# A change to a kernel

A Trainium2 kernel in Tile. Each change is traced through the code before it is run; then its result is given, and at the end why.

## The inputs

From the reference program:

~~~python
D_MODEL = 1024
BATCH = 1
SEQ = 256
DEPTH = 2
GRID_W = 64
CTX_LEN = 256
WIN_H = 8
WIN_W = 16
HD_A = 64
H_A = D_MODEL // 2 // HD_A
H_B = 4
DV_B = D_MODEL // 2 // H_B
DK_B = DV_B // 2
MLSTM_CHUNK = 64
HD_C = 128
H_C = D_MODEL // HD_C
KV_C = max(H_C // 4, 1)
Q_BLOCK = 128
ROPE_THETA = 10000.0
N_EXPERTS = 16
N_GROUPS = 4
EXP_PER_GROUP = N_EXPERTS // N_GROUPS
TOP_K = 2
D_FF_EXPERT = D_MODEL // 2
N_EVEN = (DEPTH + 1) // 2
N_ODD = DEPTH // 2
D_MIX = H_A * HD_A + H_B * DV_B
SIZES_EVEN = (H_A * HD_A, H_A * HD_A, H_A * HD_A,
              H_B * DK_B, H_B * DK_B, H_B * DV_B, H_B * DV_B, 4 * H_B)
D_IN_EVEN = sum(SIZES_EVEN)
SIZES_ODD = (H_C * HD_C, KV_C * HD_C, KV_C * HD_C)
D_IN_ODD = sum(SIZES_ODD)
EPS = 1e-6
NEG_BIG = -1e30
N_HEADS = 8
HEAD_DIM = 128
N_KV_HEADS = 2
ROPE_FRACTION_DIV = 4
ROPE_THETA_2 = 500000.0
IDX_HEADS = 8
IDX_DIM = 64
TOPK_MAX = 256
CONF_WIDTH = D_MODEL
CONF_KERNEL = 31
SC_WIDTH = D_MODEL
SC_KERNEL = 3
FFN_DIM = 2816
def setup_inputs(seed=0):
    out = dict(first_inputs(seed))
    for name, value in second_inputs(seed + 1).items():
        if name != "x":
            out[name + "_2"] = value
    return out
def setup_inputs(seed=0):
    import zlib
    import numpy as np
    out = dict(_drawn_inputs(seed))
    spreads = {}
    factors = {'na_q_norm_g': 8.0,
     'na_k_norm_g': 7.615,
     'na_rpb': 8.0,
     'gqa_q_norm_g': 5.25,
     'gqa_k_norm_g': 5.199,
     'q_norm_g_2': 5.98,
     'k_norm_g_2': 5.862,
     'conf_conv_b_2': 4.98,
     'conf_ln_b_2': 8.0,
     'ffn_conv_b_2': 4.958}
    for name, (base, spread) in spreads.items():
        noise = np.random.default_rng([zlib.crc32(name.encode()), seed]).standard_normal(out[name].shape)
        drawn = base * np.exp(spread * noise) if base else spread * noise
        out[name] = __import__('jax').numpy.asarray(drawn.astype(out[name].dtype))
    for name, factor in factors.items():
        out[name] = (out[name] * factor).astype(out[name].dtype)
    return out
~~~

## The kernel

This version passes the check below. Parts that the changes do not touch are left out, as marked.

~~~python
from contextlib import ExitStack
import numpy as np
import concourse.bass as bass
import concourse.tile as tile
from concourse import mybir
F32 = mybir.dt.float32
F32R = mybir.dt.float32r
BF = mybir.dt.bfloat16
I32 = mybir.dt.int32
AF = mybir.ActivationFunctionType
ALU = mybir.AluOpType
AX = mybir.AxisListType
PSUM = bass.MemoryType.PSUM
P = 128
D = 1024
KD = D // P
# ... lines 17 to 19 left out
class Core:
    def __init__(self, tc, ctx, ins):
        self.tc, self.nc, self.ins = tc, tc.nc, ins
        nc = self.nc
        pool = lambda name, bufs, **kw: ctx.enter_context(tc.tile_pool(name=name, bufs=bufs, **kw))
        self.held = []
        self.splits = []
        self.between = None
# ... lines 28 to 39 left out
        self.ident = c.tile([P, P], F32, name="ident")
# ... lines 41 to 46 left out
        for L in range(2):
# ... lines 48 to 52 left out
    def acc(self, name="acc"):
        return self.acc_p.tile([P, 512], F32, name=name, tag="acc")
    def ps(self, name="ps"):
        return self.ps_p.tile([P, 512], F32, name=name, tag="ps")
    def raw(self, more=None):
        self.turn = (self.turn + 1) % (self.RAW + (self.MORE if more else 0))
        if self.turn < self.RAW:
            return self.raw_p.tile([P, 2, 512], F32, name="raw", tag="raw")
        return more.tile([P, 2, 512], F32, name="rawm", tag="rawm", bufs=self.MORE)
    def load(self, src, n):
        raw = self.raw()
        self.nc.sync.dma_start(raw[:, :, :n], src.rearrange("(k p) n -> p k n", p=P))
        return raw
    def split_w(self, raw, n=512):
        nc = self.nc
        h = self.wh_p.tile([P, 2, 512], F32R, name="wh", tag="wh")
# ... lines 69 to 87 left out
    def lin_tok(self, x, w, n, tiles, outs, raws=None):
# ... lines 89 to 94 left out
    def lin_feat(self, x, w, n, T, out, t0=0, raws=None):
        nk = w.shape[0] // P
        for k0, h, l in self.chunks(w, n, raws):
            for j in range(n // P):
                o, first = out(j)
# ... lines 100 to 120 left out
    def split(self, h, l, src, scale=None):
        nc = self.nc
        if scale is None:
            nc.scalar.copy(h, src)
            nc.vector.tensor_tensor(l, src, h, op=ALU.subtract)
        else:
            nc.scalar.activation(h, src, AF.Copy, scale=scale)
            return nc.vector.scalar_tensor_tensor(l, src, scale, h, op0=ALU.mult, op1=ALU.subtract)
    def transpose(self, out, in_):
        n = in_.partition_size() if hasattr(in_, "partition_size") else in_.shape[0]
        self.nc.tensor.transpose(out, in_, self.ident[:n, :n])
    def rsqrt_small(self, out, ms, n):
        self.nc.gpsimd.tensor_tensor(out, ms, self.mhalf[:, :n], op=ALU.pow)
class Stats:
# ... lines 135 to 140 left out
    def gather(self, x, i=0, place=None):
# ... lines 142 to 144 left out
        last = nc.scalar.activation(sq.rearrange("p (n w) -> p n w", w=256), x, AF.Square)
# ... lines 146 to 151 left out
    def settle(self):
# ... lines 153 to 155 left out
        for i, sq in self.sq.items():
            half = sq[:, :256]
            if sq.shape[1] > 256:
                last = nc.vector.tensor_tensor(half, half, sq[:, 256:], op=ALU.add)
# ... lines 160 to 200 left out
NF = FF // P
# ... lines 202 to 204 left out
    at, n = {}, 0
    for name, w in (("n1", 8), ("cw", 8 * TAPS), ("cb", 8), ("lg", 8), ("lb", 8), ("sw", 24), ("n2", 8), ("qk", 2),
                    ("fw", 3 * 2 * NF), ("fb", 2 * NF)):
        at[name] = (n, w)
# ... lines 209 to 219 left out
def block2_layer(c, L, x, xs, w, st, out=None):
    nc, tc = c.nc, c.tc
    T = 256
    at, ncol = cols2()
# ... lines 224 to 240 left out
                t = s.tile([P, T], F32, name="nt", tag="nt", bufs=3)
# ... lines 242 to 247 left out
        c.between = lambda: next(steps, None)
    def finish(steps):
        c.between = None
        for _ in steps:
            pass
    with ExitStack() as ctx:
# ... lines 254 to 267 left out
        def conv_in(j):
            first = j == 0
# ... lines 270 to 349 left out
        ps = c.ps()
# ... lines 351 to 471 left out
        oh, ol = c.pair2()
# ... lines 473 to 515 left out
                t_ = s.tile([P, T], F32, name="nt", tag="nt", bufs=3)
                nc.vector.scalar_tensor_tensor(t_, conf[:, k, :], g("lg", k), r, op0=ALU.mult, op1=ALU.mult)
# ... lines 518 to 539 left out
    with ExitStack() as ctx:
# ... lines 541 to 543 left out
        fh = s.tile([P, NF, T], F32R, name="fh")
        fl = s.tile([P, NF, T], F32R, name="fl")
        def conv(ps, dst, f0, first):
            u = s.tile([P, 2, T + 2], F32, name="u", tag="u", bufs=2)
            nc.gpsimd.memset(u[:, :, :2], 0.0)
            if first:
# ... lines 550 to 553 left out
            for i in range(2):
                f = f0 + i
                nc.scalar.activation(dst[:, i, :], ps[:, i, :], AF.Identity, bias=g("fb", f), scale=g("fw", 3 * f + 2))
# ... lines 557 to 559 left out
        for j0 in range(0, NF, 4):
# ... lines 561 to 563 left out
            first = j0 == 0
            if first:
                stepwise(steps)
            ba = c.lin_feat2(xs if first else h, w["w_up"][:, c0:c0 + n], n)
            for b in range(n // 256):
                t_ = s.tile([P, 2, T], F32, name="ga", tag="ga", bufs=4)
                conv(ba[b], t_, j0 + 2 * b, first)
                gs.append(t_)
            ba = c.lin_feat2(xs if first else h, w["w_up"][:, FF + c0:FF + c0 + n], n)
            if first:
                finish(steps)
            for b in range(n // 256):
                va = s.tile([P, 2, T], F32, name="va", tag="va", bufs=2)
                conv(ba[b], va, NF + j0 + 2 * b, first)
# ... lines 578 to 581 left out
                c.split(fh[:, k:k + 2, :], fl[:, k:k + 2, :], th)
        if out is not None:
            xt = to_token_major(c, s, x)
            for j in range(2):
                cols = slice(j * 512, j * 512 + 512)
                ba = [c.acc(), c.acc()]
                c.lin_tok((fh, fl), w["w_down"][:, cols], 512, (0, 1), ba)
                for t in range(2):
                    nc.vector.tensor_tensor(xt[t][:, cols], xt[t][:, cols], ba[t], op=ALU.add)
                    nc.sync.dma_start(out[t * P:(t + 1) * P, cols], xt[t][:, cols])
            return None, None
        st, xs = Stats(c), c.pair2()
        for j in range(2):
            ba = c.lin_feat2((fh, fl), w["w_down"][:, j * 512:(j + 1) * 512], 512)
            for b in range(2):
                k = 4 * j + 2 * b
                nc.vector.tensor_tensor(x[:, k:k + 2, :], x[:, k:k + 2, :], ba[b], op=ALU.add)
                scaled(c, xs, x, c.n1[:, L + 1, :], (k, k + 1))
                (st.gather_later if j else st.gather)(x[:, k:k + 2, :])
    return xs, st
def block2_consts(c, pool):
    nc = c.nc
    c.const2 = pool
    part = lambda n: pool.tile([P, KD, 256], F32R, name=n, tag=n)
    c.pair2 = lambda: (part("bh"), part("bl"))
    bh = part("bh")
# ... lines 608 to 611 left out
    return bh, part("bl")
def to_feature_major(c, xt, x, st, i0):
    nc = c.nc
    for t in range(2):
        for j in range(2):
            ps = c.ps()
            for i in range(4):
                c.transpose(ps[:, i * P:(i + 1) * P], xt[:, t, (4 * j + i) * P:(4 * j + i + 1) * P])
# ... lines 620 to 622 left out
def to_token_major(c, pool, x):
    nc = c.nc
    out = []
    for t in range(2):
        xt = pool.tile([P, D], F32, name=f"xt{t}")
        for j in range(2):
# ... lines 629 to 631 left out
            nc.vector.tensor_copy(xt[:, 4 * j * P:(4 * j + 4) * P], ps)
        out.append(xt)
# ... lines 634 to 647 left out
class Mods:
    def __init__(self, c, L):
        self.c, self.L = c, L
        self.m = c.b1.tile([P, 48, 2], F32, name=f"mod{L}")
        self.b = c.b1.tile([P, 48], F32, name=f"adab{L}")
        c.nc.sync.dma_start(self.b, c.ins[f"adab_{L}"])
    def part(self, sc, bank, slots=()):
        c, nc = self.c, self.c.nc
        w = c.ins["ada_w"][self.L]
        o = bank()
        for k in range(KD):
# ... lines 659 to 662 left out
            for g in range(4):
                nc.tensor.matmul(o[32 * g:32 * g + 32, :], c.cs[:, k, :], raw[g // 2][:, g % 2, :], start=k == 0,
                                 stop=k == KD - 1, skip_group_check=True)
            if k < KD - 1:
                yield
        row = c.const.tile([P, 512], F32, name="adarow", tag="sq", bufs=3)
        nc.scalar.copy(row, o)
        pt = c.ps("adat")
        for j in range(4):
            c.transpose(pt[:, j * P:(j + 1) * P], row[:, j * P:(j + 1) * P])
        src = pt.rearrange("p (j g r) -> p g j r", g=4, r=32)[:, :, :, 0:2]
        dst = self.m[:, 16 * sc:16 * sc + 16, :].rearrange("p (g j) r -> p g j r", g=4)
        bias = self.b[:, 16 * sc:16 * sc + 16].rearrange("p (g j) -> p g j", g=4)
        for r in range(2):
            nc.vector.tensor_tensor(dst[:, :, :, r], src[:, :, :, r], bias, op=ALU.add)
# ... lines 678 to 680 left out
    def scale(self, name, i, gain):
        nc = self.c.nc
        a = self.c.b1.tile([P, KD, 2], F32, name=f"{name}{self.L}")
# ... lines 684 to 687 left out
def modulate(c, s, segs, A, mods, shift, put, ring=None):
    for k in range(KD):
        for i, (x, r, rstd) in enumerate(segs):
            if ring is None:
                t = s.tile([P, 256], F32, name="nt", tag="nt", bufs=3)
            else:
                t = ring[:, (k * len(segs) + i) % ring.shape[1], :]
            ins = c.nc.vector.scalar_tensor_tensor(t, x[:, k, :], A[:, k, r:r + 1], rstd, op0=ALU.mult, op1=ALU.mult)
            put(i, k, t, mods.col(shift, k, r))
    return ins.ins
def modulate_split(c, s, segs, A, mods, h):
    nc = c.nc
    def put(i, k, t, b):
        hv, lv = (v[:, k, 256 * i:256 * i + 256] for v in h)
        nc.scalar.activation(hv, t, AF.Identity, bias=b)
        nc.vector.scalar_tensor_tensor(lv, t, b, hv, op0=ALU.add, op1=ALU.subtract)
    modulate(c, s, segs, A, mods, 0, put)
def modulate_normed(c, s, segs, A, mods, h):
    nc = c.nc
    for k, (xn, r, t0) in ((k, seg) for k in range(KD) for seg in segs):
        hv, lv = (v[:, k, t0:t0 + 256] for v in h)
        a, b = A[:, k, r:r + 1], mods.col(0, k, r)
        nc.scalar.activation(hv, xn[:, k, :], AF.Identity, bias=b, scale=a)
        t = s.tile([P, 256], F32, name="nt", tag="nt", bufs=2)
        nc.vector.tensor_scalar(t, xn[:, k, :], a, b, op0=ALU.mult, op1=ALU.add)
        nc.vector.tensor_tensor(lv, t, hv, op=ALU.subtract)
def softmax_rows(c, s, pr, ps, n, scale=None):
# ... lines 715 to 720 left out
    nc.scalar.activation(pr[:, :n], ps[:, :n], AF.Exp, bias=mx, scale=1.0 if scale is None else scale, accum_out=sm)
    nc.vector.reciprocal(sm, sm)
    nc.vector.tensor_scalar(pr[:, :n], pr[:, :n], sm, None, op0=ALU.mult)
def even_mixer(c, s, h, nMr, gq, xl, xc, mods, ada):
    nc, ins = c.nc, c.ins
    W = ins["even_w_in"]
    c.between = lambda: ada(1)
# ... lines 728 to 738 left out
    banks = [c.acc() for _ in range(4)]
# ... lines 740 to 745 left out
    c.split(wgh, wgl, wg)
    o = c.acc()
# ... lines 748 to 750 left out
    nc.scalar.activation(G, o, AF.Identity, bias=cst[:, 2:3])
    ps = c.ps()
# ... lines 753 to 758 left out
    for o, c0 in ((pi, 0), (pf, 64)):
        for p in range(4):
            nc.tensor.matmul(o[0:32, p * P:(p + 1) * P], Gt[:, p, c0:c0 + 32], c.ident, start=True, stop=True,
                             skip_group_check=True)
            nc.tensor.matmul(o[32:64, p * P:(p + 1) * P], Gt[:, order[p], c0 + 32:c0 + 64], rev, start=True,
                             stop=True, skip_group_check=True)
# ... lines 765 to 770 left out
    nc.scalar.activation(e1, e1, AF.Ln, bias=c.ones[:R, 0:1])
# ... lines 772 to 784 left out
    for p in range(4):
        xq = t2((P, 3, R))
        ps = c.ps()
        for i in range(3):
            nc.tensor.transpose(ps[:, i * R:(i + 1) * R], q3[i][:, p * P:(p + 1) * P], c.ident[:R, :R])
# ... lines 790 to 793 left out
    ps = c.ps()
# ... lines 795 to 799 left out
    banks = [c.acc() for _ in range(4)]
# ... lines 801 to 812 left out
    for dst, c0, gain in ((qaT, 0, gqs), (kaT, 512, cst[:, 1:2])):
        banks = [c.acc() for _ in range(4)]
# ... lines 815 to 818 left out
        for t in range(4):
# ... lines 820 to 827 left out
            nc.vector.tensor_tensor(qn, qn, m.unsqueeze(2).to_broadcast((P, 8, 64)), op=ALU.mult)
            qns.append(qn)
        late = dst, qns, gain
    va = s.tile([P, 4, 512], F32, name="va", tag="va")
    banks = [c.acc() for _ in range(4)]
# ... lines 833 to 838 left out
    for hd in range(4):
        ada(2)
        r0 = 64 * (hd % 2)
        if hd % 2 == 0:
            qs, ks = (s.tile([P, 2, 512], F32R, name=n, tag="t4", bufs=3) for n in ("mqs", "mks"))
            for v, j in ((qs, hd // 2), (ks, 2 + hd // 2)):
                c.split(v[:, 0, :], v[:, 1, :], mqk[:, j, :])
        qT, kT = qs[r0:r0 + 64], ks[r0:r0 + 64]
        nb = []
        for d in range(2):
            b = c.ps()
            nc.tensor.matmul(b, c.ident[:8, 4 * d + hd:4 * d + hd + 1].to_broadcast((8, P)), nMr, start=True, stop=True)
            nb.append(b)
        PT = {}
        for jt in range(4):
            i0 = 0 if jt < 2 else 256
            S = c.acc()
            c.mm3(S[:, i0:], [kT[:, a, jt * P:(jt + 1) * P] for a in (0, 1)], [qT[:, a, i0:] for a in (0, 1)], True, True)
            for d in range(2):
# ... lines 858 to 862 left out
                bias = gq[:, jt, 0, 4 * d + hd:4 * d + hd + 1]
                dg = slice(jt * P, (jt + 1) * P)
                nc.vector.tensor_tensor(E[:, dg], nb[d][:, dg], tri[:, d, :], op=ALU.add)
                nc.scalar.activation(E[:, dg], E[:, dg], AF.Exp, bias=bias)
                for a, b in rest:
                    nc.scalar.activation(E[:, a:b], nb[d][:, a:b], AF.Exp, bias=bias)
# ... lines 869 to 873 left out
        for it in range(4):
            num = c.acc()
            for d in range(2):
                js = need[d][it]
                for j in js:
                    p0 = it * P - (0 if j < 2 else 256)
                    nc.tensor.matmul(num[:, 129 * d:129 * d + 129], PT[d, j][:, p0:p0 + P], mv[:, j, hd, :],
# ... lines 881 to 883 left out
            nc.vector.scalar_tensor_tensor(dn, nv[:, :, 128], -1.0, gq[:, it, 2, hd:hd + 5:4], op0=ALU.mult,
# ... lines 885 to 887 left out
            hv = hm[:, it, hd, :]
# ... lines 889 to 891 left out
    banks = [c.acc() for _ in range(4)]
# ... lines 893 to 898 left out
    for t in range(4):
# ... lines 900 to 906 left out
        for hd in range(4):
            nc.vector.scalar_tensor_tensor(y[:, hd, :], hm[:, t, hd, :], m[:, hd:hd + 1], mg_g[:, hd * P:(hd + 1) * P],
# ... lines 909 to 911 left out
        ps = c.ps()
        for j in range(4):
            c.transpose(ps[:, j * P:(j + 1) * P], y[:, j, :])
        c.split(cat[0][:, 4:8, t * P:(t + 1) * P], cat[1][:, 4:8, t * P:(t + 1) * P],
                ps.rearrange("p (j q) -> p j q", q=P), scale=0.5)
    for hp in range(4):
        ada(1)
        qk = s.tile([P, 4, 512], F32R, name="naqk", tag=("mv", "hm")[hp % 2])
        for i, v in enumerate((qaT, kaT)):
            c.split(qk[:, 2 * i, :], qk[:, 2 * i + 1, :], v[:, hp, :])
        for seg in (1, 0):
            nk = 4 if seg else 2
            po = c.ps()
            for i in range(2):
                hd = 2 * hp + i
                r0 = 64 * i
                if seg:
                    bias = t2((P, 2, 256), "nab")
                    nc.sync.dma_start(bias, ins["e_rpb"][hd])
                pT = t4((P, 4, 2, P), "pT")
                for tq in range(2):
                    q0 = 256 * seg + tq * P
                    ps = c.acc()
                    c.mm3(ps[:, :nk * P], [qk[r0:r0 + 64, a, q0:q0 + P] for a in (0, 1)],
                          [qk[r0:r0 + 64, a, :nk * P] for a in (2, 3)], True, True)
                    if seg:
                        nc.vector.tensor_tensor(ps[:, 256:], ps[:, 256:], bias[:, tq, :], op=ALU.add)
# ... lines 939 to 944 left out
                for b in range(nk):
                    nc.tensor.matmul(po[r0:r0 + 64, :256], va[:, b, hd * 64:hd * 64 + 64],
                                     pT[:, b].rearrange("p t q -> p (t q)"), start=b == 0, stop=b == nk - 1,
                                     skip_group_check=True)
            t0 = 256 * seg
            c.split(cat[0][:, hp, t0:t0 + 256], cat[1][:, hp, t0:t0 + 256], po[:, :256])
    c.between = None
    ada(upto=24)
    st = Stats(c)
    for j in range(2):
        banks = [c.acc() for _ in range(4)]
        c.lin_feat(cat, ins["even_w_out"][:, j * 512:(j + 1) * 512], 512, 512, lambda i: (banks[i], True))
        for i in range(4):
            k = 4 * j + i
            for x, r, t0 in ((xc, 1, 0), (xl, 0, 256)):
                nc.vector.scalar_tensor_tensor(x[:, k, :], banks[i][:, t0:t0 + 256], mods.col(2, k, r), x[:, k, :],
# ... lines 961 to 963 left out
NE, FE = 16, 512
LATE = 2
AHEAD = 5
def rest_of_experts(c, s, L, segs, mods, hd, oh, wk, pk, overi, nt):
    nc, tc, ins = c.nc, c.tc, c.ins
    T = nt * P
    w1, w3, w2 = (ins[n][L] for n in ("exp_w1", "exp_w3", "exp_w2"))
    rest_d = c.dram.tile([NE, T], F32, name=f"rest{L}")
    flag = nc.values_load(overi[0:1, 0:1], min_val=0, max_val=1)
    with tc.If(flag > 0):
        rest = s.tile([P, nt, NE], F32, name="rest", tag="beats")
        part = s.tile([P, nt, NE], F32, name="restp", tag="rank")
        w = s.tile([P, 2, nt], F32, name="restw")
        nc.vector.tensor_scalar(w, pk, float(P), None, op0=ALU.is_ge)
        nc.vector.tensor_tensor(w, wk, w, op=ALU.mult)
        for k in range(2):
            nc.vector.tensor_tensor(part if k else rest, oh[:, k], w[:, k].unsqueeze(2).to_broadcast((P, nt, NE)),
                                    op=ALU.mult)
        nc.vector.tensor_tensor(rest, rest, part, op=ALU.add)
# ... lines 983 to 989 stand in the diff
            wc = s.tile([P, nt], F32, name="restc")
            nc.sync.dma_start(wc, rest_d[bass.ds(e, 1), :].rearrange("o (t p) -> p (o t)", p=P))
            for t in range(nt):
                row = s.tile([P, D], F32, name="resth", tag="xt", bufs=2)
                nc.sync.dma_start(row, hd[t * P:(t + 1) * P, :])
                hT = s.tile([P, KD, P], F32, name="resthT", tag="xt", bufs=2)
                for j in range(2):
                    ps = c.ps()
                    for i in range(4):
                        c.transpose(ps[:, i * P:(i + 1) * P], row[:, (4 * j + i) * P:(4 * j + i + 1) * P])
                    nc.vector.tensor_copy(hT[:, 4 * j:4 * j + 4, :], ps.rearrange("p (i q) -> p i q", q=P))
# ... lines 1001 to 1007 stand in the diff
                nc.scalar.activation(f, a, AF.Tanh, scale=0.5)
                nc.vector.scalar_tensor_tensor(f, f, 1.0, a, op0=ALU.add, op1=ALU.mult)
                nc.vector.scalar_tensor_tensor(f, f, 0.5, b, op0=ALU.mult, op1=ALU.mult)
                ps = c.ps()
                for i in range(4):
                    c.transpose(ps[:, i * P:(i + 1) * P], f[:, i * P:(i + 1) * P])
                fT = s.tile([P, 4, P], F32, name="restt", tag="xt", bufs=2)
                nc.vector.tensor_copy(fT, ps.rearrange("p (i q) -> p i q", q=P))
                x, r = segs[t // 2]
                t0 = (t % 2) * P
# ... lines 1018 to 1024 stand in the diff
                    y = s.tile([P, FE], F32, name="resty", tag="xt", bufs=2)
                    nc.scalar.activation(y, o, AF.Copy, scale=wc[:, t:t + 1])
                    ps = c.ps()
                    for i in range(4):
                        c.transpose(ps[:, i * P:(i + 1) * P], y[:, i * P:(i + 1) * P])
                    for i in range(4):
                        k = 4 * j + i
                        nc.vector.scalar_tensor_tensor(x[:, k, t0:t0 + P], ps[:, i * P:(i + 1) * P], mods.col(5, k, r),
                                                       x[:, k, t0:t0 + P], op0=ALU.mult, op1=ALU.add)
def zeros(c, L, T, zero):
    nc = c.nc
    yd = c.dram.tile([2 * T, D], F32, name=f"yd{L}")
    nc.gpsimd.memset(zero, 0.0)
    for i in range(2 * T // P):
        nc.sync.dma_start(yd[i * P:(i + 1) * P, :].rearrange("p (a n) -> p a n", a=2),
                          zero.unsqueeze(1).to_broadcast((P, 2, 512)))
    return yd
def moe(c, s, L, segs, mods, A, st, yd, later):
    nc, tc, ins = c.nc, c.tc, c.ins
    T = 256 * len(segs)
    nt = T // P
    w1, w3, w2 = (ins[n][L] for n in ("exp_w1", "exp_w3", "exp_w2"))
    c.MORE = 20 if later else 19
    rw = s.tile([P, KD, 32], F32, name="rw")
    nc.sync.dma_start(rw, ins["m_rw"])
    mc = s.tile([P, 2 * NE + 12 + 2 * P], F32, name="mc")
    nc.sync.dma_start(mc, ins["m_cst"])
    rb = mc[:, 0:NE]
    tokp = mc[:, NE:NE + 12].rearrange("p (a t) -> p a t", a=3)
    slot = mc[:, NE + 12:NE + 12 + P]
    pick = mc[:, NE + 12 + 2 * P:]
    cr = c.ps()
    for k in range(KD):
# ... lines 1058 to 1069 stand in the diff
    rstds = st.rstd(0, len(segs))
    made = []
# ... lines 1072 to 1084 stand in the diff
    nc.vector.tensor_copy(ub, mc[:, NE + 12 + P:NE + 12 + 2 * P])
    ob = s.tile([P, P], BF, name="ob")
    nc.gpsimd.memset(ob, 1.0)
    small = lambda n, *w, dt=F32: s.tile([P, *w, nt, NE], dt, name=n)
    beats = s.tile([P, nt * 4, 16], F32, name="beats")
    nc.gpsimd.memset(beats, 0.0)
    sc, sl = small("sc"), small("sl")
    known = nc.scalar.activation(sc, lg[:, :nt * NE].rearrange("p (t e) -> p t e", e=NE), AF.Tanh, scale=0.5).ins
    hd = c.dram.tile([T, D], F32, name=f"hd{L}")
    xts = []
    for t in range(nt):
# ... lines 1096 to 1106 stand in the diff
    tt = nc.vector.tensor_tensor
    nc.vector.tensor_scalar(sc, sc, 0.5, 0.5, op0=ALU.mult, op1=ALU.add)
    tt(sl, sc, rb.unsqueeze(1).to_broadcast((P, nt, NE)), op=ALU.add)
    pr = sl.rearrange("p t (g a b) -> p (t g) a b", a=2, b=2)
    hi = s.tile([P, nt * 4, 2], F32, name="hi")
    tt(hi, pr[:, :, :, 0], pr[:, :, :, 1], op=ALU.max)
    two = s.tile([P, nt * 4, 2], F32, name="two")
    tt(two, pr[:, :, :, 0], pr[:, :, :, 1], op=ALU.add)
    gs, g2 = (s.tile([P, nt * 4], F32, name=n) for n in ("gs", "g2"))
# ... lines 1116 to 1127 left out
    tt(fg, fg, fh2.rearrange("p t h -> p (t h)").unsqueeze(2).to_broadcast((P, nt * 2, 2)), op=ALU.mult)
# ... lines 1129 to 1131 left out
    for e, f, op in ((2, 0, ALU.is_ge), (0, 2, ALU.is_gt)):
        tt(ab[:, :, e:e + 2, f:f + 2], v[:, :, f:f + 2].unsqueeze(2).to_broadcast(shp),
           v[:, :, e:e + 2].unsqueeze(3).to_broadcast(shp), op=op)
# ... lines 1135 to 1139 left out
    oh = small("oh", 2)
    g16 = lambda a: a.rearrange("p t (g e) -> p (t g) e", g=4)
    fgb = fg.rearrange("p h b -> p (h b)").unsqueeze(2).to_broadcast((P, nt * 4, 4))
    nc.vector.scalar_tensor_tensor(g16(both), rank, 1.5, fgb, op0=ALU.is_lt, op1=ALU.mult)
    for k in range(2):
        nc.vector.scalar_tensor_tensor(g16(oh[:, k]), rank, float(k), fgb, op0=ALU.is_equal, op1=ALU.mult)
    pp = c.ps()
    for t in range(nt + 1):
        for j in range(min(t + 1, nt)):
            nc.tensor.matmul(pp[:, t * NE:(t + 1) * NE], ub if j == t else ob, both[:, j, :], start=j == 0,
                             stop=j == min(t, nt - 1), skip_group_check=True)
    q0 = s.tile([P, nt], F32, name="q0")
    nc.vector.scalar_tensor_tensor(q0, pp[:, 0:nt * NE:NE], 1.0, both[:, :, 0], op0=ALU.add, op1=ALU.mult)
# ... lines 1153 to 1176 stand in the diff
    nc.vector.tensor_tensor(rk[:, :, :, 1, :], oh, tokp[:, 1:3, :nt].unsqueeze(3).to_broadcast(shp), op=ALU.mult)
    tp = small("tp", 2)
    nc.vector.tensor_tensor(tp, oh, pp[:, :nt * NE].rearrange("p (t e) -> p t e", e=NE).unsqueeze(1).to_broadcast(shp),
                            op=ALU.mult)
    pk = s.tile([P, 2, nt], F32, name="pk")
    nc.vector.tensor_reduce(pk, tp, axis=AX.X, op=ALU.add)
    po = c.ps()
    sbs = [s.tile([P, nt, P], F32R, name="slotb", tag=t) for t in ("fh", "fl")]
    sb = []
    for n, (k, t) in enumerate((k, t) for k in range(2) for t in range(nt)):
        b = sbs[k][:, t, :]
        nc.vector.tensor_scalar(b, slot, pk[:, k, t:t + 1], None, op0=ALU.is_equal)
        nc.tensor.matmul(po[:, :2 * NE], b, rk[:, k, t].rearrange("p a e -> p (a e)"), start=n == 0,
                         stop=n == 2 * nt - 1, skip_group_check=True)
        sb.append((b, k, t))
# ... lines 1192 to 1200 left out
    overi = s.tile([1, 1], I32, name="overi")
    nc.vector.tensor_copy(overi, over[0:1, 1:2])
    ws = small("ws", 2)
    nc.vector.tensor_tensor(ws, oh, sc.unsqueeze(1).to_broadcast(shp), op=ALU.mult)
    wk = s.tile([P, 2, nt], F32, name="wk")
    nc.vector.tensor_reduce(wk, ws, axis=AX.X, op=ALU.add)
    den = s.tile([P, nt], F32, name="den")
    nc.vector.tensor_tensor(den, wk[:, 0], wk[:, 1], op=ALU.add)
    nc.vector.reciprocal(den, den)
    nc.vector.tensor_tensor(wk, wk, den.unsqueeze(1).to_broadcast((P, 2, nt)), op=ALU.mult)
    nc.vector.tensor_tensor(ws, oh, wk.unsqueeze(3).to_broadcast(shp), op=ALU.mult)
# ... lines 1212 to 1218 stand in the diff
        v = raw if w.shape[-1] == 512 else raw.rearrange("p a n -> p (a n)").unsqueeze(1)
        c.lastload = nc.sync.dma_start(v, w.rearrange("(p k a) n -> k p a n", k=4, p=P)[k]).ins
        return raw
    parts = lambda w: [lambda k=k: part(w, k) for k in range(4)]
    queue = []
    for e in range(NE + 1):
        if e < NE:
            queue += parts(w1[e]) + parts(w3[e])
        if e > 0:
            queue += parts(w2[e - 1])
    c.turn = c.RAW - 1
    ready = []
    for i in range(c.RAW + c.MORE):
        with tc.issue_after(c.lastload) if i >= c.MORE else ExitStack():
            ready.append(queue.pop(0)())
    def take():
# ... lines 1235 to 1241 stand in the diff
                                     bounds_check=T - 1, oob_is_err=False)
    def tokens(e):
        xg = xgs[e % 3]
        for j in range(2):
            ps = c.ps()
            for i in range(4):
                c.transpose(ps[:, i * P:(i + 1) * P], xg[:, (4 * j + i) * P:(4 * j + i + 1) * P])
            split_tokens(j, ps)
        if e + 2 < NE:
            gather(e + 2)
        return xh, xl
    def up(e, x, last):
        a, b = c.acc(), c.acc()
        c.lin_tok(x, w1[e], 512, (0,), (a,), raws=take)
        if last is not None:
            last = features(last)
# ... lines 1258 to 1260 left out
        f = s.tile([P, FE], F32, name="mtf", tag="mtf")
        q = lambda a: a.rearrange("t (p i) -> t p i", i=4)
        nc.vector.tensor_tensor(f.rearrange("t (i p) -> t p i", i=4), q(th), q(b), op=ALU.mult)
        return f, last
    def features(f):
        ps = c.ps()
        for i in range(4):
            c.transpose(ps[:, i * P:(i + 1) * P], f[:, i * P:(i + 1) * P])
        c.split(fh, fl, ps.rearrange("p (i q) -> p i q", q=P), scale=0.5)
        return fh, fl
    done = [None, None]
    def down(e, fh, fl):
        o = [c.acc(), c.acc()]
        for k in range(4):
            wh, wl = c.split_w(take())
            for j in range(2):
                done[0] = c.mm3(o[j], (fh[:, k, :], fl[:, k, :]), (wh[:, j, :], wl[:, j, :]), k == 0, k == 3)
        w = wsl[:, e:e + 1]
        if e < NE - LATE:
            y = s.tile([P, D], F32, name="ye", tag="xt", bufs=2)
            for j in range(2):
                nc.scalar.activation(y[:, j * 512:(j + 1) * 512], o[j], AF.Copy, scale=w)
            scatter(e, y)
        else:
            yh, yl = (s.tile([P, D], F32R, name=n, tag="rawm", bufs=c.MORE) for n in ("yh", "yl"))
            for j in range(2):
                done[1] = c.split(yh[:, j * 512:(j + 1) * 512], yl[:, j * 512:(j + 1) * 512], o[j], scale=w)
            return yh, yl
# ... lines 1289 to 1296 stand in the diff
        for t in range(nt):
            g = []
            for k in range(2):
                g.append(c.raw().rearrange("p a b -> p (a b)"))
                nc.sync.dma_start(g[k], rows[t, :, k])
            gs.append(g)
    x, f = (xh, xl), None
    ys = []
# ... lines 1305 to 1310 stand in the diff
                    nc.tensor.matmul(pw[:, :NE], b, wsr[:, a, k, t], start=a == n == 0, stop=a == 1 and n == 2 * nt - 1,
# ... lines 1312 to 1317 stand in the diff
            ys.append(down(e - 1, *last))
        if e == NE - LATE:
            rows_back()
            which = s.tile([P, LATE, T], F32R, name="which", tag="rawm", bufs=c.MORE)
            for i in range(LATE):
                for t in range(nt):
                    nc.vector.tensor_scalar(which[:, i, t * P:(t + 1) * P], slot, float(P * t), lastt[:, i:i + 1],
                                            op0=ALU.add, op1=ALU.is_equal)
    f = features(f)
    ys.append(down(NE - 1, *f))
    ys = ys[NE - LATE:]
    for g in gs:
        with tc.issue_after(done[1].ins if g is gs[-1] else c.splits[-1]):
            nc.vector.tensor_tensor(g[0], g[0], g[1], op=ALU.add)
    def first_sum(k, ts):
        for t in ts:
            nc.tensor.matmul(banks[k][:, t * P:(t + 1) * P], gs[t][0][:, k * P:(k + 1) * P], c.ident, start=t == 0,
                             stop=False, skip_group_check=True)
    st = Stats(c)
    banks = []
    with tc.issue_after(done[0].ins):
        banks += [(c.ps if k < 3 else c.acc)() for k in range(AHEAD)]
# ... lines 1340 to 1342 left out
        for k in range(KD):
            if k >= AHEAD:
                banks.append(c.acc())
                first_sum(k, range(nt))
            ps = banks[k]
            for i, yy in enumerate(ys):
                for a, y in enumerate(yy):
                    nc.tensor.matmul(ps[:, :T], y[:, k * P:(k + 1) * P], which[:, i, :], start=False,
                                     stop=i == LATE - 1 and a == 1, skip_group_check=True)
            for i, (x, r) in enumerate(segs):
                nc.vector.scalar_tensor_tensor(x[:, k, :], ps[:, 256 * i:256 * i + 256], mods.col(5, k, r), x[:, k, :],
                                               op0=ALU.mult, op1=ALU.add)
            if k % 2:
                for i, (x, r) in enumerate(segs):
# ... lines 1357 to 1361 left out
    if not later:
        c.held = [(st.settle().ins, q.ins)] * 3
    return st
def odd_mixer(c, s, xl, xc, st, mods, A, ada):
    nc, ins = c.nc, c.ins
# ... lines 1367 to 1378 left out
    h.append(s.tile([P, KD, 512], F32R, name="hl"))
    rstds = st.rstd(0, 2)
    modulate_split(c, s, ((xc, 1, rstds[0]), (xl, 0, rstds[1])), A, mods, h)
# ... lines 1382 to 1385 left out
    for a in range(2):
        bc = lambda v: v.unsqueeze(1).to_broadcast((P, 2, v.shape[-1]))
# ... lines 1388 to 1391 left out
    def heads(pv, n, a, t, dst, m=None):
# ... lines 1393 to 1412 left out
        bc = lambda v: v.unsqueeze(1).to_broadcast((P, n, v.shape[-1]))
# ... lines 1414 to 1418 left out
    c.between = lambda: ada(1)
    banks = [c.acc() for _ in range(4)]
# ... lines 1421 to 1437 left out
    for j in range(2):
        banks = [c.acc() for _ in range(2)]
# ... lines 1440 to 1447 left out
    c.between = None
    for hd in range(8):
        ada(2)
        if hd == 1:
            queries(1)
        g0 = hd // 4
        pT = pTs[hd % 3]
        for tq in range(2):
            ps = c.acc()
            nc.tensor.matmul(ps, qT[:, hd, tq * P:(tq + 1) * P], kT[:, g0, :], start=True, stop=True)
            pr = t2((P, 512))
            softmax_rows(c, s, pr, ps, 512, qm[:, tq, hd:hd + 1])
# ... lines 1460 to 1467 left out
        c.split(cat[0][:, hd, :], cat[1][:, hd, :], po[:, :256])
    ada(upto=40)
    st = Stats(c)
    for j in range(2):
        banks = c.lin_feat2(cat, ins["odd_w_out"][:, j * 512:(j + 1) * 512], 512)
        for i in range(4):
            k = 4 * j + i
            nc.vector.scalar_tensor_tensor(xl[:, k, :], banks[i // 2][:, i % 2, :], mods.col(2, k, 0), xl[:, k, :],
                                           op0=ALU.mult, op1=ALU.add)
            st.add(0, xl[:, k:k + 1, :])
# ... lines 1478 to 1497 left out
def layout2(inp, L):
    v = lambda n: np.asarray(inp[n + "_2"])[L]
# ... lines 1500 to 1507 left out
def layout1(inp):
# ... lines 1509 to 1511 left out
    for L in range(2):
        out[f"adab_{L}"] = chan(v("ada_b")[L])
        out[f"gains_{L}"] = np.concatenate([chan(v("norm_mix_g")[L]), chan(v("norm_ffn_g")[L])], axis=1)
    w = v("even_w_in")[0]
    place = {0: 0, 1: 64, 2: 32, 3: 96}
    wg = np.zeros((D, P), np.float32)
# ... lines 1518 to 1560 left out
def program(tc, ins, out):
    nc = tc.nc
    with ExitStack() as ctx:
        c = Core(tc, ctx, ins)
        xl = c.act.tile([P, KD, 256], F32, name="xl")
        with ExitStack() as b1:
            c.b1 = b1.enter_context(c.tmp_pool(name="b1"))
            xc = c.b1.tile([P, KD, 256], F32, name="xc")
            with c.tmp_pool(name="even") as s:
# ... lines 1570 to 1572 left out
                xt = []
                for n, tag in (("ctx", "hm"), ("x", "va")):
                    xt.append(s.tile([P, 2, D], F32, name="xt", tag=tag))
                    nc.sync.dma_start(xt[-1], ins[n].rearrange("(t p) n -> p t n", p=P))
                silu_cols(c)
                gains = []
                for L in range(2):
                    g = c.b1.tile([P, 16], F32, name=f"gains{L}")
                    nc.sync.dma_start(g, ins[f"gains_{L}"])
                    gains.append(g)
                mods = [Mods(c, 0), Mods(c, 1)]
                st = Stats(c)
                for i, x in enumerate((xc, xl)):
                    to_feature_major(c, xt[i], x, st, 2 * i)
# ... lines 1587 to 1590 left out
                first = mods[0].part(0, c.acc, slots)
                for _ in range(4):
                    next(first)
                xn = []
                for i, x in enumerate((xc, xl)):
                    r = st.rstd(2 * i)[0]
                    xn.append(s.tile([P, KD, 256], F32, name=f"xn{i}", tag=("mqk", "mv")[i]))
                    for k in range(KD):
                        nc.vector.tensor_tensor(xn[i][:, k, :], x[:, k, :], r, op=ALU.mult)
                for _ in first:
                    pass
                A = mods[0].scale("A", 1, gains[0][:, 0:8])
                modulate_normed(c, s, ((xn[0], 1, 0), (xn[1], 0, 256)), A, mods[0], h)
                bank = lambda: c.st_p.tile([P, 512], F32, name="ada", tag="st")
                later = (None for m, i in ((0, 1), (0, 2), (1, 0), (1, 1), (1, 2)) for _ in mods[m].part(i, bank))
# ... lines 1606 to 1611 left out
                st, yd = even_mixer(c, s, h, nMr, gq, xl, xc, mods[0], ada)
            A = mods[0].scale("B", 4, gains[0][:, 8:16])
            with c.tmp_pool(name="moe0") as s:
                st = moe(c, s, 0, [(xc, 1), (xl, 0)], mods[0], A, st, yd, False)
            A = mods[1].scale("A", 1, gains[1][:, 0:8])
            with c.tmp_pool(name="odd") as s:
                st, yd = odd_mixer(c, s, xl, xc, st, mods[1], A, ada)
            A = mods[1].scale("B", 4, gains[1][:, 8:16])
            with c.tmp_pool(name="moe1") as s:
                st = moe(c, s, 1, [(xl, 0)], mods[1], A, st, yd, True)
        xs = block2_consts(c, ctx.enter_context(c.tmp_pool(name="const2")))
        c.held = scaled(c, xs, xl, c.n1[:, 0, :], range(KD))[5:0:-2]
        for L in range(2):
            w = {n: ins[n][L] for n in W2}
            w["cols"], w["qkg"] = ins[f"cols_{L}"], ins[f"qkg_{L}"]
            xs, st = block2_layer(c, L, xl, xs, w, st, out if L == 1 else None)
def host_arrays(inputs):
# ... lines 1629 to 1637 left out
    for L in range(2):
        for n, a in layout2(inputs, L).items():
            arrays[f"{n}_{L}"] = a
    return {n: np.ascontiguousarray(a) for n, a in arrays.items()}
def kernel(**inputs):
# ... lines 1643 to 1646 left out
    ins = {n: nc.dram_tensor(f"in_{n}", a.shape, mybir.dt.from_np(a.dtype), kind="ExternalInput").ap()
           for n, a in arrays.items()}
    out = nc.dram_tensor("out", (256, D), F32, kind="ExternalOutput").ap()
# ... lines 1650 to 1652 left out
    return np.asarray(r.results[0]["out"]).reshape(1, 256, D)
~~~

## The check

Each version is built for the chip and then run in the instruction-level simulator with its race detector on. The run must end, and the outputs must be finite and agree with the reference within bounds. A version can fail by a data race, a semaphore race, a deadlock, NaN or inf, wrong values, a read of memory that it has not written, or a refusal by the build. The simulator fills memory that was never written with NaN and refuses most reads of bytes that still belong to an earlier tile. Tile gives a tile its slot at its first write; tiles of one tag take their slots in the order in which the code first writes them, while other ready work may be reordered; a deadlock over slots is found when the kernel is built.

## Change 1, to the kernel above

~~~diff
--- before.py
+++ after.py
@@ -983,7 +983,7 @@
         ps = c.ps()
         for t in range(nt):
             c.transpose(ps[:NE, t * P:(t + 1) * P], rest[:, t, :])
-        rr = s.tile([NE, T], F32, name="restr", tag="mtf")
+        rr = s.tile([NE, T], F32, name="restr", tag="nt")
         nc.vector.tensor_copy(rr, ps[:NE, :T])
         nc.sync.dma_start(rest_d[:, :], rr)
         with tc.For_i(0, NE, 1) as e:
@@ -1001,7 +1001,7 @@
                 a, b = c.acc(), c.acc()
                 for o, w in ((a, w1), (b, w3)):
                     for k in range(KD):
-                        wt = s.tile([P, FE], F32, name="restm", tag="mtf")
+                        wt = s.tile([P, FE], F32, name="restm", tag="nt")
                         nc.sync.dma_start(wt, w[bass.ds(e, 1), :, :].rearrange("o (p k) n -> k p (o n)", k=KD)[k])
                         nc.tensor.matmul(o, hT[:, k, :], wt, start=k == 0, stop=k == KD - 1)
                 f = s.tile([P, FE], F32, name="restf", tag="xt", bufs=2)
@@ -1018,7 +1018,7 @@
                 for j in range(2):
                     o = c.acc()
                     for k in range(4):
-                        wt = s.tile([P, FE], F32, name="restm", tag="mtf")
+                        wt = s.tile([P, FE], F32, name="restm", tag="nt")
                         nc.sync.dma_start(wt, w2[bass.ds(e, 1), k * P:(k + 1) * P, j * 512:(j + 1) * 512]
                                           .rearrange("o p n -> p (o n)"))
                         nc.tensor.matmul(o, fT[:, k, :], wt, start=k == 0, stop=k == 3)
@@ -1058,12 +1058,6 @@
         nc.tensor.matmul(cr[:NE, 0:2], rw[:, k, :NE], mods.m[:, 24 + k, :], start=k == 0, stop=k == KD - 1)
     crs = s.tile([NE, 2], F32, name="crs")
     nc.vector.tensor_copy(crs, cr[:NE, 0:2])
-    lg = c.acc()
-    lgt = lambda t: lg[:, t * NE:(t + 1) * NE]
-    for t in range(nt):
-        r = segs[t // 2][1]
-        nc.tensor.matmul(lgt(t), crs[:, r:r + 1].to_broadcast((NE, P)), c.ident[:NE, :NE], start=t == 0, stop=False,
-                         skip_group_check=True)
     hh = [s.tile([P, 2, T], F32, name="hT", tag=t) for t in ("xg0", "xg1", "xg2", "xh")]
     hT = lambda k, cols: hh[k // 2][:, k % 2, cols]
     ring = s.tile([P, 4 if nt > 2 else 3, 256], F32, name="nt", tag="nt")
@@ -1072,13 +1066,18 @@
     part = [c.acc() for _ in segs]
     def put(i, k, u, b):
         g = 32 * (k % 4)
-        made.append(nc.tensor.matmul(part[i][g:g + 32, :256], rw[:, k, :], u, start=k < 4, stop=k >= 4,
-                                     skip_group_check=True).ins)
-        nc.scalar.activation(hT(k, slice(256 * i, 256 * i + 256)), u, AF.Identity, bias=b)
+        nc.tensor.matmul(part[i][g:g + 32, :256], rw[:, k, :], u, start=k < 4, stop=k >= 4, skip_group_check=True)
+        made.append(nc.scalar.activation(hT(k, slice(256 * i, 256 * i + 256)), u, AF.Identity, bias=b).ins)
     last = modulate(c, s, [(x, r, rstds[i]) for i, (x, r) in enumerate(segs)], A, mods, 3, put, ring)
     sg = s.tile([P, T], F32, name="sg", tag="mtf")
     for i in range(len(segs)):
         nc.vector.tensor_copy(sg[:, 256 * i:256 * i + 256], part[i][:, :256])
+    lg = c.acc()
+    lgt = lambda t: lg[:, t * NE:(t + 1) * NE]
+    for t in range(nt):
+        r = segs[t // 2][1]
+        nc.tensor.matmul(lgt(t), crs[:, r:r + 1].to_broadcast((NE, P)), c.ident[:NE, :NE], start=t == 0, stop=False,
+                         skip_group_check=True)
     for t in range(nt):
         nc.tensor.matmul(lgt(t), sg[:, t * P:(t + 1) * P], pick, start=False, stop=True, skip_group_check=True)
     ub = s.tile([P, P], BF, name="ub")
@@ -1096,11 +1095,10 @@
         xt = s.tile([P, D], F32, name="xt", tag=("xt", "xt", "nt", "xg0")[t], **({"bufs": 2} if t < 2 else {}))
         xv = xt.rearrange("t (j p) -> t p j", j=KD)
         for j in range(2):
+            ps = c.ps() if (2 * t + j) % 2 else c.acc()
+            for i in range(4):
+                c.transpose(ps[:, i * P:(i + 1) * P], hT(4 * j + i, slice(t * P, (t + 1) * P)))
             with tc.issue_after(made[-1]):
-                ps = c.ps()
-                for i in range(4):
-                    c.transpose(ps[:, i * P:(i + 1) * P], hT(4 * j + i, slice(t * P, (t + 1) * P)))
-            with tc.issue_after(known):
                 nc.scalar.copy(xv[:, 64 * j:64 * j + 64, :], ps.rearrange("t (p j) -> t p j", j=KD))
         nc.gpsimd.dma_start(hd[t * P:(t + 1) * P, :], xt)
         xts.append(xt)
@@ -1153,24 +1151,23 @@
     hot = s.tile([P, nt, P], F32, name="hot", tag="mtf")
     for t in range(nt):
         placed = nc.vector.tensor_scalar(hot[:, t, :], slot, 1.0, q0[:, t:t + 1], op0=ALU.add, op1=ALU.is_equal).ins
-    c.held = [(placed,)] * 2 + [(last, made[-1])]
-    first = []
-    for j in range(2):
+    c.held = [(placed,)] * 2 + [(last, known)]
+    xh, xl = (s.tile([P, KD, P], F32R, name=n, tag=n) for n in ("xh", "xl"))
+    def split_tokens(j, ps):
+        c.split(xh[:, 4 * j:4 * j + 4, :], xl[:, 4 * j:4 * j + 4, :], ps.rearrange("p (i q) -> p i q", q=P))
+    def first_tokens(j):
         ps = c.ps()
         for i in range(4):
             for t in range(nt):
                 nc.tensor.matmul(ps[:, i * P:(i + 1) * P], xts[t][:, (4 * j + i) * P:(4 * j + i + 1) * P], hot[:, t, :],
                                  start=t == 0, stop=t == nt - 1, skip_group_check=True)
-        first.append(ps)
-    xh, xl = (s.tile([P, KD, P], F32R, name=n, tag=n) for n in ("xh", "xl"))
-    def split_tokens(j, ps):
-        c.split(xh[:, 4 * j:4 * j + 4, :], xl[:, 4 * j:4 * j + 4, :], ps.rearrange("p (i q) -> p i q", q=P))
-    for j in range(2):
-        split_tokens(j, first[j])
+        split_tokens(j, ps)
+    first_tokens(0)
     xgs = [None] * 3
-    for i in (1, 2, 0):
-        xgs[i] = s.tile([P, D], F32, name=f"xg{i}", tag=f"xg{i}")
-        nc.gpsimd.memset(xgs[i], 0.0)
+    def places(*which):
+        for i in which:
+            xgs[i] = s.tile([P, D], F32, name=f"xg{i}", tag=f"xg{i}")
+            nc.gpsimd.memset(xgs[i], 0.0)
     shp = (P, 2, nt, NE)
     rk = s.tile([P, 2, nt, 2, NE], F32R, name="rk")
     nc.vector.tensor_tensor(rk[:, :, :, 0, :], oh, tokp[:, 0, :nt].unsqueeze(1).unsqueeze(3).to_broadcast(shp), op=ALU.mult)
@@ -1212,7 +1209,6 @@
     wsr = small("wsr", 2, 2, dt=F32R)
     nc.scalar.copy(wsr[:, 0], ws)
     nc.vector.tensor_tensor(wsr[:, 1], ws, wsr[:, 0], op=ALU.subtract)
-    fh, fl = (s.tile([P, 4, P], F32R, name=n, tag=n) for n in ("fh", "fl"))
     th = s.tile([P, FE], F32, name="mth")
     def part(w, k):
         raw = c.raw(s)
@@ -1235,7 +1231,6 @@
         if queue and len(ready) < c.RAW + c.MORE:
             ready.append(queue.pop(0)())
         return ready.pop(0)
-    rest_of_experts(c, s, L, segs, mods, hd, oh, wk, pk, overi, nt)
     def gather(e):
         nc.gpsimd.indirect_dma_start(out=xgs[e % 3], out_offset=None, in_=hd[:, :],
                                      in_offset=bass.IndirectOffsetOnAxis(ap=idx[:, e:e + 1], axis=0),
@@ -1289,8 +1284,14 @@
     def scatter(e, y):
         nc.gpsimd.indirect_dma_start(out=yd[:, :], out_offset=bass.IndirectOffsetOnAxis(
             ap=idx[:, NE + e:NE + e + 1], axis=0), in_=y, in_offset=None, bounds_check=2 * T - 1, oob_is_err=False)
+    places(1, 2)
     gather(1)
     gather(2)
+    c.between = lambda: between()
+    def between():
+        c.between = None
+        first_tokens(1)
+        places(0)
     rows = yd.rearrange("(t p k) d -> t p k d", p=P, k=2)
     gs = []
     def rows_back():
@@ -1305,6 +1306,7 @@
     for e in range(NE):
         f, last = up(e, x, f)
         if e == 0:
+            rest_of_experts(c, s, L, segs, mods, hd, oh, wk, pk, overi, nt)
             pw = c.ps()
             for a in range(2):
                 for n, (b, k, t) in enumerate(sb):
@@ -1312,6 +1314,7 @@
                                      skip_group_check=True)
             wsl = s.tile([P, NE], F32, name="wsl")
             nc.vector.tensor_copy(wsl, pw[:, :NE])
+            fh, fl = (s.tile([P, 4, P], F32R, name=n, tag=n) for n in ("fh", "fl"))
         if e + 1 < NE:
             x = tokens(e + 1)
         if e > 0:
~~~

### Trace

1. The hunks, in order.
 - `restr` and both `restm` tiles move from tag "mtf" to tag "nt".
 - The `lg` bank and its bias matmuls move from before `hh` to after the `sg` copies.
 - `made` now holds ACT instructions instead of PE ones.
 - The token transposes alternate `c.acc()` and `c.ps()`. Their copies are issued after `made[-1]`, no longer after `known`.
 - `c.held` ends with `(last, known)`. The token split becomes `first_tokens(j)`: half 0 at once, half 1 later. The `xg` memsets become `places(...)`.
 - The `fh, fl` tiles are created inside the loop at e == 0.
 - `rest_of_experts` moves to after `up(0)`.
 - `places(1, 2)` precedes the gathers, and `c.between` carries `first_tokens(1)` and `places(0)`.

2. Tag "nt". Could the expert block deadlock on it? Its tiles are `ring`, then with nt = 4 `xt` of t = 2, then `restr`, then `restm`. The ring is 4·256·4 = 4096 bytes, `xt` is 1024·4 = 4096, and `restr` and `restm` are 512·4 = 2048. With nt = 2 the ring is 3072 bytes and `restr` is 1024. The slot does not grow. The ring's last readers are the `put` matmul and activation. The last readers of `xts[2]` are its DMA to `hd` and the `first_tokens(1)` matmuls, which must precede the If. They run in `up(0)`, if `c.between` is called there (step 5). The wait can therefore be met.

3. Tag "mtf". The order is `sg`, `hot`, then `f` of `up(0)`. `f` stays live until `features(last)` in `up(1)`, while the expert block stands between. Had `restr` kept "mtf", it would wait for a read traced after it; the renaming removes that. `hot` is read by `first_tokens(0)` and `first_tokens(1)`, both traced before `f` is written at the end of `up(0)`. That order closes without a cycle.

4. The moved `lg` group. Is its accumulation still correct? The first matmul has `start=t == 0`, writes 128 partitions and so clears the bits of the whole bank; t = 1..3 overwrite their own 16 columns with the bits clear; then `pick` accumulates with `start=False`. The Trainium skill's PSUM page states exactly that rule: a first matmul clears the bank's bits on the quadrants it writes, and later ones overwrite where clear and add where set. Nothing else enters that bank. `crs` is copied from `cr` before. Banks of tag "acc" are first written in the order `part[0]`, `part[1]`, `lg`, then the transposes. Other code takes four acc banks at once, so three plus one fit. `part` is freed by the `sg` copies, which now precede `lg`.

5. Second half of the first tokens. Does `up(0)` read `xh[:, 4:8]` before anything writes it? `first_tokens(0)` writes k = 0..3. `lin_tok(x, w1[0], ..., raws=take)` walks four raw parts of two k each: 0-1, 2-3, 4-5, 6-7. `between` clears itself and writes k = 4..7 through `split_tokens(1, ps)`. The call of `c.between` is among the omitted lines 69 to 120. Printed uses such as `c.between = lambda: ada(1)`, set around `lin_*` calls, show a hook that runs in the linear loops. A call at any of the first two parts precedes the read of k = 4. The exact place is not printed, so this stays the main uncertainty and no failure follows from it.

6. The `xg` tiles. Is one read before it exists? `gather(1)` and `gather(2)` follow `places(1, 2)`, and the memset covers rows that an out-of-bounds index skips. `xgs[0]` is first used by `gather(3)` in `tokens(1)`, after `up(0)` and so after `places(0)`. With nt = 4, tag "xg0" holds `hh[0]`, then `xt` of t = 3. The latter's copy for j = 0 follows the last transposes that read `hh[0]`, since k = 0, 1 belong to j = 0. Its last readers are the DMA to `hd` and `first_tokens(1)`, traced just before `places(0)`. `xh` takes over `hh[3]` after the j = 1 transposes. No slot waits for a later reader.

7. The expert block's other tiles. "xt" has two slots, holding `xts[0]` and `xts[1]` until `first_tokens(1)`; both are free before the If. Inside, `row` and `hT` fill them, `f` follows the transposes of `row`, `fT` follows the matmuls on `hT`, and each `y` finds a slot whose reader is traced earlier. "beats" and "rank" were finished with by the ranking. In PSUM, `a` and `b` of `up(0)` are consumed by `th` and `f` before the If. `oh`, `wk`, `pk` and `overi` are written before it, and nothing rewrites them. The block updates `x`, which moe reads again in the final sum.

8. In-flight work at the If. The raw loads queued before it take initial slots or ones freed by splits inside `up(0)`, because `take` appends only after a part has been popped. The two gathers now also run before the block, and read `hd` as the block does. Reads do not conflict, and the writes of `hd` are ordered as DRAM tile accesses.

9. `fh, fl`. Do they displace `slotb` too soon? `sbs` share the tags and are read by the `pw` matmuls at e == 0. The first write of the new tiles is in `features`, called first from `up(1)` with last set. The name `fh` is assigned at e == 0 before that call, and `up(0)` has `last is None`. The closure finds a value.

10. Order edges. `made[-1]` and `known` are ACT instructions, `last` and `placed` DVE ones, all traced before the instructions that follow them. The copies sit on ACT after `made[-1]`, which needs only the ring. `known` may now be reordered against the copies, but it reads `lg` and writes `sc`, which they do not touch. The transposes no longer wait for all of `put`, yet each reads `hT` through tracked writes. No backward edge arises.

11. Legality. The ACT copies from PSUM write fp32 to SBUF, the Pool engine handles only SBUF memsets and DMA in the changed hunks, and no new operand type appears.

12. Weighing. No certain fault was met. The riskiest new access is the read of `xh[:, 4:8]` in `up(0)`, closed by `first_tokens(1)` inside `between` provided that the hook runs in the first parts. The next riskiest is "nt" in the moved If, closed by the same call. The forecast is a pass, with the unseen hook as the remaining doubt.

Verdict before the run: it passes the check (chance of passing: 77 in 100).

### Result

The version passed the check.

## Why change 1 passed

A near version deadlocked:

~~~text
DeadlockException: Deadlock detected!
Tile wh_4303 (needed by I-4305, InstTensorCopy from kernel.py::74) is waiting for a slot of tag 'wh' (without tag= or offset=, a tile's tag is its name) of pool 'wh' (bufs=3); all of that tag's slots are held by wh_4246, wh_4279, wh_4291.
Tile xg0_4275 (needed by I-4276, InstMemset from kernel.py::1170) is waiting for a slot of tag 'xg0' (without tag= or offset=, a tile's tag is its name) of pool 'moe0' (bufs=1); all of that tag's slots are held by xt_3498.
Tile restr_3721 (needed by I-3707, BassTileConditionalBlock from kernel.py::973) is waiting for a slot of tag 'mtf' of pool 'moe0' (bufs=1); all of that tag's slots are held by hot_3560.
[cut]
~~~

From that version to this one (the hunks that bear on the fault; 5 others are left out):

~~~diff
--- before.py
+++ after.py
@@ -984,5 +984,5 @@
         for t in range(nt):
             c.transpose(ps[:NE, t * P:(t + 1) * P], rest[:, t, :])
-        rr = s.tile([NE, T], F32, name="restr", tag="mtf")
+        rr = s.tile([NE, T], F32, name="restr", tag="nt")
         nc.vector.tensor_copy(rr, ps[:NE, :T])
         nc.sync.dma_start(rest_d[:, :], rr)
@@ -991,7 +991,7 @@
             nc.sync.dma_start(wc, rest_d[bass.ds(e, 1), :].rearrange("o (t p) -> p (o t)", p=P))
             for t in range(nt):
-                row = s.tile([P, D], F32, name="resth", tag="xg1")
+                row = s.tile([P, D], F32, name="resth", tag="xt", bufs=2)
                 nc.sync.dma_start(row, hd[t * P:(t + 1) * P, :])
-                hT = s.tile([P, KD, P], F32, name="resthT", tag="xg2")
+                hT = s.tile([P, KD, P], F32, name="resthT", tag="xt", bufs=2)
                 for j in range(2):
                     ps = c.ps()
@@ -1286,5 +1285,4 @@
         nc.gpsimd.indirect_dma_start(out=yd[:, :], out_offset=bass.IndirectOffsetOnAxis(
             ap=idx[:, NE + e:NE + e + 1], axis=0), in_=y, in_offset=None, bounds_check=2 * T - 1, oob_is_err=False)
-    rest_of_experts(c, s, L, segs, mods, hd, oh, wk, pk, overi, nt)
     places(1, 2)
     gather(1)
@@ -1309,4 +1307,5 @@
         f, last = up(e, x, f)
         if e == 0:
+            rest_of_experts(c, s, L, segs, mods, hd, oh, wk, pk, overi, nt)
             pw = c.ps()
             for a in range(2):
~~~

The easiest place to break is the conditional expert block, because it stands between a tile's first write and that tile's last reader. The rule comes from the section "The check" and the message: a tile gets its slot at first write, and the build finds a cycle over slots.

`first_tokens(1)` reads `hot` and every `xts[t]`, and runs from `between` inside `up(0)`. In the near version `rest_of_experts` stood before `places(1, 2)`, so before that read. The message names the pair: `restr_3721`, needed by the conditional block, waits for 'mtf', held by `hot_3560`. `xg0_4275`, needed by a memset, waits for `xt_3498`, likely the t = 3 `xt`, whose last reader is also `first_tokens(1)`. The stalled 'wh' ring is likely a consequence.

The line that keeps it right is the call under `if e == 0:` after `f, last = up(e, x, f)`: both halves have then been read. The tags must follow the move. `f` of `up(0)` now holds "mtf" until `features(last)` in `up(1)`, so `restr` uses "nt". The filled `xgs[1]` and `xgs[2]` await `tokens`, so `row` and `hT` use "xt". Changing `restr` to "nt" alone, with the block left early, would likely wait on `xts[2]` (not run).

On a chip. No chip run of this version is shown, and a pass in the simulator leaves that open.

The trace in hindsight. The forecast was right. Step 2 decided it: the "nt" readers "must precede the If", and they run in `up(0)`; step 3 gives the matching reason for leaving "mtf", and step 6 traces `xg0` to the same reader. The slot sizes (4096, 3072, 2048 and 1024 bytes) recount correctly.

Step 10 is false where `made[-1]` "needs only the ring": the activation also reads `bias=b`, from `mods.col`. The order it argues is unaffected.

Step 5 rested on left-out lines for the place of the hook. The pass settles that it runs early enough. In the message, `xg0_4275` is numbered between `wh_4246` and `wh_4279`, so the hook likely runs after the first weight split. Parts of step 7 (`th`, "beats", "rank") also rested on left-out lines.

To carry over. When a conditional block moves past deferred work, check for each tag that its tiles share whether the current holder's last reader is traced before the block; this case likely needed both the later call and the other tags (neither was run alone).
